# A change to a kernel

A Trainium2 kernel in Tile for eight cores. Each change is traced through the code before it is run; then its result is given, and at the end why.

## The inputs

From the reference program:

~~~python
D_MODEL = 1024
BATCH = 1
SEQ = 1024
DEPTH = 1
GDN_HEADS = 4
GDN_DK = 128
GDN_DV = 128
GDN_CONV = 4
GDN_CHUNK = 64
NSA_HEADS = 8
NSA_KV_HEADS = 2
NSA_DH = 64
CMP_BLOCK = 32
CMP_STRIDE = 16
CMP_HIDDEN = 256
SEL_BLOCK = 64
SEL_TOPK = 16
SEL_Q_BLOCK = 64
WINDOW = 512
WIN_Q_BLOCK = 128
FORCE_SCORE = 1e9
D_FF = 2816
FFN_CONV = 3
DN_ALPHA = (2 * DEPTH) ** 0.25
DN_BETA = (8 * DEPTH) ** -0.25
LN_EPS = 1e-5
RMS_EPS = 1e-6
GDN_QK = GDN_HEADS * GDN_DK
GDN_VW = GDN_HEADS * GDN_DV
NSA_QW = NSA_HEADS * NSA_DH
NSA_KVW = NSA_KV_HEADS * NSA_DH
IN_SIZES = (GDN_QK, GDN_QK, GDN_VW, GDN_VW, GDN_HEADS, GDN_HEADS,
            NSA_QW, NSA_KVW, NSA_KVW, NSA_KVW, NSA_KVW, NSA_KVW, NSA_KVW, 3 * NSA_HEADS,
            2 * D_MODEL)
D_IN = sum(IN_SIZES)
IN_SPLIT = [int(v) for v in np.cumsum(IN_SIZES)[:-1]]
kernel_name = "hybrid_gdn_nsa_convffn_deepnorm"
~~~

The reference program's inputs, by name, type and shape, before any split over the cores:

~~~text
x: bfloat16 [1, 1024, 1024]
w_in: bfloat16 [1, 1024, 5408]
gdn_conv_w: bfloat16 [1, 4, 1536]
gdn_a_log: bfloat16 [1, 4]
gdn_dt_bias: bfloat16 [1, 4]
gdn_norm_w: bfloat16 [1, 128]
cmp_pos_k: bfloat16 [1, 32, 64]
cmp_w1_k: bfloat16 [1, 2048, 256]
cmp_w2_k: bfloat16 [1, 256, 64]
cmp_pos_v: bfloat16 [1, 32, 64]
cmp_w1_v: bfloat16 [1, 2048, 256]
cmp_w2_v: bfloat16 [1, 256, 64]
w_branch_gdn: bfloat16 [1, 512, 1024]
w_branch_nsa: bfloat16 [1, 512, 1024]
w_out: bfloat16 [1, 1024, 1024]
ln1_g: bfloat16 [1, 1024]
ln1_b: bfloat16 [1, 1024]
w_up: bfloat16 [1, 1024, 5632]
ffn_conv_w: bfloat16 [1, 3, 5632]
w_down: bfloat16 [1, 2816, 1024]
ln2_g: bfloat16 [1, 1024]
ln2_b: bfloat16 [1, 1024]
~~~

## The kernel

This version passes the check below.

~~~python
import numpy as np
import ml_dtypes
import concourse.bass as bass
import concourse.tile as tile
from concourse import mybir
BF = mybir.dt.bfloat16
F32 = mybir.dt.float32
AF = mybir.ActivationFunctionType
ALU = mybir.AluOpType
AX = mybir.AxisListType
GROUPS = [list(range(8))]
NEG = -1e30
ALPHA = 2.0 ** 0.25
FG = [(0, 6), (6, 6), (12, 5), (17, 5)]
def input_shard_spec():
    return {}
def _consts():
    i = np.arange(128)
    P, C = i[:, None], i[None, :]
    ident = (P == C).astype(np.float32)
    half = (P // 64) == (C // 64)
    parts = {}
    parts["ident"] = ident
    parts["mcn"] = np.where(C > P, NEG, 0.0)
    parts["mct"] = np.where(C < P, NEG, 0.0)
    parts["mfn"] = np.where(C <= P, NEG, 0.0)
    parts["mft"] = np.where(P <= C, NEG, 0.0)
    q = np.arange(1024)
    n = np.arange(64)
    ok = (16 * n[None, :] + 31 <= q[:, None]) & (n[None, :] < 63)
    cn = np.where(ok, 0.0, NEG)
    parts["ccn"] = cn.reshape(8, 128, 64).transpose(1, 0, 2).reshape(128, 512)
    ct = np.full((128, 1024), NEG)
    ct[:64] = cn.T
    parts["cct"] = ct
    for lv in range(6):
        b = 1 << lv
        m = ((P // (2 * b)) == (C // (2 * b))) & ((C // b) % 2 == 1) & ((P // b) % 2 == 0) & half
        parts["lv%d" % lv] = m.astype(np.float32)
    parts["mean"] = np.full((128, 128), 1.0 / 1024)
    parts["rms"] = np.full((128, 2), 1.0 / 128)
    fl = np.ones((128, 16))
    fl[:, 0] = 0
    parts["flag"] = fl
    cb_off, cols, o = {}, [], 0
    for k, v in parts.items():
        cb_off[k] = (o, v.shape[1])
        cols.append(v)
        o += v.shape[1]
    cb = np.ascontiguousarray(np.concatenate(cols, 1)).astype(ml_dtypes.bfloat16)
    f = {}
    f["identf"] = ident
    f["cum"] = ((P <= C) & half).astype(np.float32)
    f["tot"] = half.astype(np.float32)
    f["p0"] = np.repeat((i < 64).astype(np.float32)[:, None], 128, 1)
    f["p1"] = np.repeat((i >= 64).astype(np.float32)[:, None], 128, 1)
    f["mq"] = np.where((P <= C) & half, 0.0, NEG)
    f["ma"] = np.where((P < C) & half, 0.0, NEG)
    f["hm"] = np.stack([(i < 64), (i >= 64)], 1).astype(np.float32)
    f["mhalf"] = np.full((128, 16), -0.5)
    cf_off, cols, o = {}, [], 0
    for k, v in f.items():
        cf_off[k] = (o, v.shape[1])
        cols.append(v)
        o += v.shape[1]
    cf = np.ascontiguousarray(np.concatenate(cols, 1)).astype(np.float32)
    return cb, cb_off, cf, cf_off
def kernel(tc, ins, outs, dbg=None):
    nc = tc.nc
    V, S, G, T = nc.vector, nc.scalar, nc.gpsimd, nc.tensor
    cb_np, cbo, cf_np, cfo = _consts()
    cb_d = nc.inline_tensor(cb_np)
    cf_d = nc.inline_tensor(cf_np)
    from contextlib import ExitStack
    st = ExitStack()
    with st:
        P = st.enter_context(tc.sbuf_pool(name="P", bufs=1))
        AR = st.enter_context(tc.sbuf_pool(name="AR", bufs=1))
        R = st.enter_context(tc.sbuf_pool(name="R", bufs=2))
        PA = st.enter_context(tc.psum_pool(name="PA", bufs=3))
        PN = st.enter_context(tc.psum_pool(name="PN", bufs=1))
        PB = st.enter_context(tc.psum_pool(name="PB", bufs=2))
        cur = [0]
        def arena(name, shape, dt, at=None):
            n = int(np.prod(shape[1:])) * (2 if dt == BF else 4)
            n = (n + 31) // 32 * 32
            if at is None:
                at = cur[0]
                cur[0] += n
            return AR.tile(shape, dt, name=name, offset=at)
        def pa(shape, dt=F32):
            return PA.tile(shape, dt, name="pa", tag="pa")
        def pn(shape, dt=F32):
            return PN.tile(shape, dt, name="pn", tag="pn")
        def pb(shape, dt=F32):
            return PB.tile(shape, dt, name="pb", tag="pb")
        pid_sp = nc.sync.partition_id()
        pid_v = nc.vector.partition_id()
        def col(off, size, mult, div=1):
            e = pid_sp if div == 1 else pid_sp // div
            return bass.ds(e * mult + off, size)
        NCB = cb_np.shape[1] - 128
        cb = P.tile([128, NCB], BF, name="cb")
        cf = P.tile([128, cf_np.shape[1]], F32, name="cf")
        idt = P.tile([128, 128], BF, name="idt")
        def CB(k):
            o, n = cbo[k]
            return cb[:, o - 128:o - 128 + n]
        def CF(k):
            o, n = cfo[k]
            return cf[:, o:o + n]
        ident = idt[:]
        wbr = arena("wbr", [128, 8, 1024], BF)
        wout = arena("wout", [128, 8, 1024], BF)
        gs_at = cur[0]
        gsrc = arena("gsrc", [128, 8, 3, 130], BF)
        gr_at = cur[0]
        grecv = arena("grecv", [128, 8, 3, 130], BF)
        og_at = cur[0]
        cur[0] += 2080
        or_at = cur[0]
        org = arena("org", [64, 8, 130], BF)
        cur[0] += 32
        va = arena("va", [128, 2, 8, 65], BF)
        gth = arena("gth", [128, 8, 3], F32)
        E0 = cur[0]
        wup = [None] * 4
        wt = arena("wt", [128, 8, 840], BF)
        wmix = arena("wmix", [128, 8, 256], BF)
        xT = arena("xT", [128, 8, 1026], BF)
        xs_at = cur[0]
        xs = arena("xs", [128, 8, 1024], BF)
        w1 = arena("w1", [128, 2, 16, 256], BF, at=xs_at)
        cur[0] = max(cur[0], E0 + 49152)
        E_end = cur[0]
        win = ins["w_in"]
        def ld(dst, src, eng=None):
            (eng or nc.sync).dma_start(out=dst, in_=src)
        def lw(c0, n, sl, dst=None):
            d = (wt if dst is None else dst)
            ld(d[:, :, c0:c0 + n], win[0, :, sl].rearrange("(k p) c -> p k c", p=128))
        xr = ins["x"][0].rearrange("(b p) d -> p b d", p=128)
        nc.scalar.dma_start(out=idt[:], in_=cb_d[:, 0:128])
        for i in range(4):
            ld(xs[:, 2 * i:2 * i + 2, :], xr[:, 2 * i:2 * i + 2, :], nc.scalar if i == 1 else nc.sync)
        lw(128, 128, col(512, 128, 128, 2))
        lw(0, 128, col(0, 128, 128, 2))
        lw(320, 64, col(1024, 64, 64))
        lw(256, 64, col(1536, 64, 64))
        cwq = P.tile([128, 4], BF, name="cwq")
        cwk = P.tile([128, 4], BF, name="cwk")
        cwv = P.tile([128, 4], BF, name="cwv")
        cw = ins["gdn_conv_w"]
        ld(cwq[:], cw[0, :, col(0, 128, 128, 2)].rearrange("j c -> c j"))
        ld(cwk[:], cw[0, :, col(512, 128, 128, 2)].rearrange("j c -> c j"))
        ld(cwv[64:128, :], cw[0, :, col(1024, 64, 64)].rearrange("j c -> c j"))
        lw(704, 64, col(2952, 64, 64, 4))
        lw(768, 64, col(3208, 64, 64, 4))
        lw(832, 1, col(2048, 1, 1, 2))
        lw(833, 1, col(2052, 1, 1, 2))
        lw(834, 3, col(3336, 3, 3))
        sc2 = P.tile([128, 2], BF, name="sc2")
        ld(sc2[:, 0:1], ins["gdn_a_log"][0:1, col(0, 1, 1, 2)].broadcast_to([128, 1]))
        ld(sc2[:, 1:2], ins["gdn_dt_bias"][0:1, col(0, 1, 1, 2)].broadcast_to([128, 1]))
        nw = P.tile([64, 1], BF, name="nw")
        ld(nw[:], ins["gdn_norm_w"][0:1, bass.ds((pid_sp % 2) * 64, 64)].rearrange("o c -> c o"))
        ld(cf[:], cf_d[:, :])
        lw(384, 64, col(2056, 64, 64))
        lw(448, 64, col(2824, 64, 64, 4))
        lw(512, 64, col(3080, 64, 64, 4))
        lw(576, 64, col(2568, 64, 64, 4))
        lw(640, 64, col(2696, 64, 64, 4))
        ld(cb[:], cb_d[:, 128:])
        lw(0, 128, col(3360, 128, 128), wmix)
        lw(128, 128, col(4384, 128, 128), wmix)
        w2 = P.tile([128, 2, 2, 128], BF, name="w2")
        G.memset(w2[:], 0.0)
        pe = P.tile([128, 2, 16], BF, name="pe")
        for i, sfx in enumerate("kv"):
            for par in range(2):
                ld(pe[par * 64:par * 64 + 64, i, :], ins["cmp_pos_" + sfx][0].rearrange("(l t) d -> t d l", t=2)[par])
            ld(w2[:, i, :, 0:64], ins["cmp_w2_" + sfx][0].rearrange("(k p) d -> p k d", p=128))
        def sl(n, o=0):
            return slice(o + n * 512, o + (n + 1) * 512)
        V.memset(xT[:, :, 0:2], 0.0)
        for b in range(8):
            p = pa([128, 8, 128], BF)
            for k in range(8):
                T.transpose(p[:, k, :], xs[:, b, k * 128:(k + 1) * 128], ident)
            dst = xT[:, :, 2 + b * 128:2 + (b + 1) * 128]
            if b % 2:
                S.copy(dst, p[:])
            else:
                V.tensor_copy(dst, p[:])
        for i, sfx in enumerate("kv"):
            ld(w1[:, i, :, :], ins["cmp_w1_" + sfx][0].rearrange("(l q) h -> q l h", q=128))
        frow = R.tile([66, 2, 128], BF, name="frow", tag="frow", bufs=1)
        ld(frow[:], ins["ffn_conv_w"][0].rearrange("j (t p) -> (j t) p", p=128).rearrange("(a q) p -> q a p", q=66))
        lrow = R.tile([8, 2, 128], BF, name="lrow", tag="lrow", bufs=1)
        ld(lrow[:, 0, :], ins["ln1_g"][0].rearrange("(t p) -> t p", p=128))
        ld(lrow[:, 1, :], ins["ln1_b"][0].rearrange("(t p) -> t p", p=128))
        for r in range(2):
            src = ins["w_branch_gdn" if r == 0 else "w_branch_nsa"][0].rearrange("(k p) c -> p k c", p=128)
            ld(wbr[:, r * 4:r * 4 + 4, :], src)
        ld(wout[:], ins["w_out"][0].rearrange("(k p) c -> p k c", p=128))
        wu = ins["w_up"][0].rearrange("(k p) c -> p k c", p=128)
        def ldup(g):
            t0, n = FG[g]
            for r in range(2):
                for h in range(2):
                    ld(wup[g][:, 4 * h:4 * h + 4, r, :],
                       wu[:, 4 * h:4 * h + 4, r * 2816 + t0 * 128:r * 2816 + (t0 + n) * 128])
        cwf = P.tile([128, 12], F32, name="cwf")
        V.memset(cwf[:], 0.0)
        V.tensor_copy(cwf[:, 0:4], cwq[:])
        V.tensor_copy(cwf[:, 4:8], cwk[:])
        V.tensor_copy(cwf[64:128, 8:12], cwv[64:128, :])
        nwf = P.tile([64, 1], F32, name="nwf")
        V.tensor_scalar(nwf[:], nw[:], 0.5, None, ALU.mult)
        scf = P.tile([128, 2], F32, name="scf")
        V.tensor_copy(scf[:], sc2[:])
        osg = arena("osg", [64, 8, 130], BF)
        G.memset(osg[:, 0, 0:2], 0.0)
        g1_at = cur[0]
        diag = arena("diag", [128, 12, 128], BF)
        for i in range(12):
            V.tensor_scalar(diag[:, i, :], ident, cwf[:, i:i + 1], None, ALU.mult)
        kp_at = cur[0]
        kpT = arena("kpT", [128, 1028], BF)
        qpT = arena("qpT", [128, 1028], BF)
        vp_at = cur[0]
        vpT = arena("vpT", [128, 1028], BF)
        V.memset(kpT[:, 0:3], 0.0)
        V.memset(qpT[:, 0:3], 0.0)
        G.memset(vpT[:], 0.0)
        G.memset(gsrc[:, 0, :, 0:2], 0.0)
        G.memset(gsrc[64:128, :, 2, :], 0.0)
        V.memset(va[:, :, :, 64:65], 1.0)
        N0 = E_end + 41408
        ncur = [N0]
        def arn(name, shape, dt):
            n = int(np.prod(shape[1:])) * (2 if dt == BF else 4)
            at = ncur[0]
            ncur[0] += (n + 31) // 32 * 32
            return AR.tile(shape, dt, name=name, offset=at)
        def two(eng_v, dst, src):
            if eng_v:
                V.tensor_copy(dst, src)
            else:
                S.copy(dst, src)
        def f4(shape):
            return R.tile(shape, F32, name="f4", tag="f4", bufs=4)
        def bc(t, n, m=8):
            return t.unsqueeze(2).broadcast_to([128, m, n])
        def bc4(a):
            return a.unsqueeze(1).broadcast_to([128, 4, 128])
        def proj(w, c0, evac, m=128):
            for n in range(2):
                p = pa([128, 512])
                for k in range(8):
                    T.matmul(p[0:m, :], w[:, k, c0:c0 + m], xT[:, k, 2 + n * 512:2 + (n + 1) * 512],
                             start=(k == 0), stop=(k == 7))
                evac(n, p)
        def projb(w, c0, evac, m=128):
            p = pb([128, 1024])
            for n in range(2):
                for k in range(8):
                    T.matmul(p[0:m, sl(n)], w[:, k, c0:c0 + m], xT[:, k, 2 + n * 512:2 + (n + 1) * 512],
                             start=(k == 0), stop=(k == 7))
                    if k % 2:
                        if k == 7:
                            evac(n, p[:, sl(n)])
                        yield 0.53
        def a2a(snd, rcv):
            with tc.collective(replica_groups=GROUPS, shared_outs=[rcv], sems=1) as cc:
                (r_,) = cc.sems
                cc.remote_dma_broadcast_einops(rcv, snd, remote_sem=r_, rearrange="R p S c -> S p R c")
                cc.wait_inc(r_, 16, acquire=[rcv])
        def exchange(src_rows, snd, rcv):
            p = pa([64, 8, 128], BF)
            for b in range(8):
                T.transpose(p[:, b, :], src_rows[:, b, :], ident)
            V.tensor_copy(snd[:, 0:4, 2:130], p[:, 0:4, :])
            S.copy(snd[:, 4:8, 2:130], p[:, 4:8, :])
            V.tensor_copy(snd[:, 1:8, 0:2], p[:, 0:7, 126:128])
            a2a(snd[:], rcv[:])
        ma_at = E_end + 67712
        def main():
            proj(wt, 128, lambda n, p: two(n, kpT[:, sl(n, 3)], p[:]))
            proj(wt, 0, lambda n, p: two(n, qpT[:, sl(n, 3)], p[:]))
            def ev_zv(n, p):
                S.copy(vpT[64:128, sl(n, 3)], p[64:128, :])
                th = f4([64, 512])
                S.activation(th[:], p[0:64, :], AF.Tanh, scale=0.5)
                V.scalar_tensor_tensor(th[:], th[:], 1.0, p[0:64, :], ALU.add, ALU.mult)
                G.tensor_scalar(gsrc[0:64, n * 4:n * 4 + 4, 2, 2:130],
                                th[:].rearrange("p (s c) -> p s c", s=4), nwf[:], None, ALU.mult)
            kq_at = cur[0]
            kqr = [arena("kqr%d" % i, [128, 8, 128], BF) for i in range(2)]
            ss = arena("ss", [128, 2, 8], F32)
            rn = arena("rn", [128, 2, 8], F32)
            def conv(i):
                src, d0, r = (kpT, 4, kqr[0]) if i == 0 else (qpT, 0, kqr[1])
                for hf in range(2):
                    hs = slice(4 * hf, 4 * hf + 4)
                    p = pa([128, 4, 128])
                    for b in range(4):
                        for j in range(4):
                            o = (hf * 4 + b) * 128 + j
                            T.matmul(p[:, b, :], src[:, o:o + 128], diag[:, d0 + j, :], start=(j == 0), stop=(j == 3))
                    th = f4([128, 4, 128])
                    S.activation(th[:], p[:], AF.Tanh, scale=0.5)
                    V.scalar_tensor_tensor(r[:, hs, :], th[:], 1.0, p[:], ALU.add, ALU.mult)
                    S.activation(th[:], r[:, hs, :], AF.Square)
                    V.tensor_reduce(ss[:, i, hs], th[:], AX.X, ALU.add)
                V.tensor_scalar(ss[:, i, :], ss[:, i, :], 4e-6, None, ALU.add)
                G.tensor_tensor(rn[:, i, :], ss[:, i, :], CF("mhalf")[:, 0:8], ALU.pow)
                if i:
                    V.tensor_scalar(rn[:, 1, :], rn[:, 1, :], 128.0 ** -0.5, None, ALU.mult)
            conv(0)
            sm = arena("sm", [128, 8, 5], F32)
            for b3 in range(0, 8, 3):
                nb = min(3, 8 - b3)
                p = pa([128, nb, 133])
                for b in range(nb):
                    bb = b3 + b
                    for k in range(8):
                        T.matmul(p[:, b, :], xT[:, k, 2 + bb * 128:2 + (bb + 1) * 128], wt[:, k, 704:837],
                                 start=(k == 0), stop=(k == 7))
                V.tensor_copy(sm[:, b3:b3 + nb, :], p[:, :, 128:133])
                S.copy(va[:, 0, b3:b3 + nb, 0:64], p[:, :, 0:64])
                S.copy(va[:, 1, b3:b3 + nb, 0:64], p[:, :, 64:128])
            conv(1)
            nea = P.tile([128, 1], F32, name="nea")
            S.activation(nea[:], scf[:, 0:1], AF.Exp)
            x2 = arena("x2", [128, 16], F32)
            V.tensor_scalar(x2[:, 0:8], sm[:, :, 1], scf[:, 1:2], None, ALU.add)
            V.tensor_scalar(x2[:, 8:16], sm[:, :, 0], -1.0, None, ALU.mult)
            ab = arena("ab", [128, 16], F32)
            V.tensor_scalar(ab[:], x2[:], -1.0, None, ALU.mult)
            V.tensor_tensor(ab[:], ab[:], x2[:], ALU.min)
            S.activation(ab[:], ab[:], AF.Exp)
            lnv = arena("lnv", [128, 16], F32)
            S.activation(lnv[:], ab[:], AF.Ln, bias=1.0)
            sp = arena("sp", [128, 16], F32)
            V.scalar_tensor_tensor(sp[:], x2[:], 0.0, lnv[:], ALU.max, ALU.add)
            gg = arena("gg", [128, 8], F32)
            V.tensor_scalar(gg[:], sp[:, 0:8], nea[:], -1.0, ALU.mult, ALU.mult)
            proj(wt, 256, ev_zv)
            pg = pa([128, 4, 8])
            for i, nm in enumerate(("cum", "tot", "p0", "p1")):
                T.matmul(pg[:, i, :], CF(nm), gg[:], start=True, stop=True)
            gq = arena("gq", [128, 6, 8], F32)
            V.tensor_copy(gq[:, 0:4, :], pg[:])
            V.tensor_scalar(gq[:, 4, :], sp[:, 8:16], -1.0, None, ALU.mult)
            V.tensor_tensor(gq[:, 5, :], gq[:, 0, :], gq[:, 4, :], ALU.add)
            V.tensor_tensor(gq[:, 1, :], gq[:, 1, :], gq[:, 0, :], ALU.subtract)
            ge = arena("ge", [128, 6, 8], F32)
            S.activation(ge[:], gq[:], AF.Exp)
            kdf = arena("kdf", [128, 8, 2], F32)
            V.tensor_tensor(kdf[:], ge[:, 1, :].unsqueeze(2).broadcast_to([128, 8, 2]),
                            CF("hm").unsqueeze(1).broadcast_to([128, 8, 2]), ALU.mult)
            vbf = arena("vbf", [128, 8], F32)
            V.tensor_scalar(vbf[:], ge[:, 4, :], 0.5, None, ALU.mult)
            S.activation(gth[:], sm[:, :, 2:5], AF.Tanh, scale=0.5)
            V.tensor_scalar(gth[:], gth[:], 0.5, 0.5, ALU.mult, ALU.add)
            kn = arena("kn", [128, 8, 128], BF)
            qn = arena("qn", [128, 8, 128], BF)
            kT_at = cur[0]
            kT = arena("kT", [128, 8, 2, 128], BF)
            kde = arena("kde", [128, 8, 2, 128], BF, at=kp_at)
            qd = arena("qd", [128, 8, 128], BF)
            kvb = arena("kvb", [128, 8, 192], BF)
            DT = []
            dt_at = cur[0]
            for i, (row, mk) in enumerate(((0, "mq"), (5, "ma"))):
                dst = (kn, qn)[i]
                V.tensor_tensor(dst[:], kqr[i][:], bc(rn[:, i, :], 128), ALU.mult)
                if i:
                    yield 1.0
                p = pa([128, 8, 128], BF)
                for b in range(8):
                    T.transpose(p[:, b, :], dst[:, b, :], ident)
                S.copy(kT[:, :, i, :], p[:])
                d = arena("dt%d" % i, [128, 8, 128], BF)
                for hf in range(2):
                    pr = pa([128, 4, 128])
                    e = f4([128, 4, 128])
                    for b in range(4):
                        bb = hf * 4 + b
                        T.transpose(pr[:, b, :], gq[:, row, bb:bb + 1].broadcast_to([128, 128]), CF("identf"))
                    for b in range(4):
                        bb = hf * 4 + b
                        V.scalar_tensor_tensor(e[:, b, :], pr[:, b, :], gq[:, 0, bb:bb + 1], CF(mk), ALU.subtract, ALU.add)
                    S.activation(d[:, hf * 4:hf * 4 + 4, :], e[:], AF.Exp)
                DT.append(d)
                yield 1.0
            pv = pa([128, 8, 64])
            for b in range(8):
                for j in range(4):
                    T.matmul(pv[:, b, :], vpT[:, b * 128 + j:b * 128 + j + 128], diag[:, 8 + j, 64:128],
                             start=(j == 0), stop=(j == 3))
            thv = f4([128, 8, 64])
            S.activation(thv[:], pv[:], AF.Tanh, scale=0.5)
            V.scalar_tensor_tensor(thv[:], thv[:], 1.0, pv[:], ALU.add, ALU.mult)
            AT = arena("AT", [128, 8, 128], BF)
            QT = arena("QT", [128, 8, 128], BF)
            for hf in range(4):
                p = pa([128, 2, 2, 128])
                for b in range(2):
                    bb = hf * 2 + b
                    T.matmul(p[:, b, :, :], kT[:, bb, 0, :], kT[:, bb, :, :], start=True, stop=True)
                hs = slice(hf * 2, hf * 2 + 2)
                V.tensor_tensor(AT[:, hs, :], p[:, :, 0, :], DT[1][:, hs, :], ALU.mult)
                V.tensor_tensor(QT[:, hs, :], p[:, :, 1, :], DT[0][:, hs, :], ALU.mult)
                yield 0.5
            for par in range(2):
                G.tensor_tensor(kde[:, :, par, :], kn[:], bc(kdf[:, :, par], 128), ALU.mult)
            G.tensor_tensor(qd[:], qn[:], bc(ge[:, 0, :], 128), ALU.mult)
            G.tensor_tensor(kvb[:, :, 128:192], thv[:], bc(vbf[:], 64), ALU.mult)
            V.tensor_tensor(kvb[:, :, 0:128], kn[:], bc(ge[:, 5, :], 128), ALU.mult)
            Tm = arena("Tm", [128, 8, 128], BF, at=kq_at)
            Um = arena("Um", [128, 8, 128], BF, at=kq_at + 2048)
            for lv in range(6):
                xbs = []
                for hf in range(2):
                    hs = slice(hf * 4, hf * 4 + 4)
                    mt = R.tile([128, 4, 128], BF, name="mt", tag="mt", bufs=3)
                    V.tensor_tensor(mt[:], AT[:, hs, :], bc4(CB("lv%d" % lv)), ALU.mult)
                    px = pa([128, 4, 128])
                    for b in range(4):
                        T.matmul(px[:, b, :], mt[:, b, :], ident if lv == 0 else Tm[:, hf * 4 + b, :],
                                 start=True, stop=True)
                    if lv == 0:
                        V.tensor_tensor(Um[:, hs, :], bc4(ident), mt[:], ALU.subtract)
                        V.tensor_tensor(Tm[:, hs, :], bc4(ident), px[:], ALU.subtract)
                    else:
                        xb = R.tile([128, 4, 128], BF, name="xb", tag="xb", bufs=3)
                        S.copy(xb[:], px[:])
                        xbs.append(xb)
                yield 0.6
                for hf, xb in enumerate(xbs):
                    hs = slice(hf * 4, hf * 4 + 4)
                    if lv < 5:
                        py = pa([128, 4, 128])
                        for b in range(4):
                            T.matmul(py[:, b, :], Um[:, hf * 4 + b, :], xb[:, b, :], start=True, stop=True)
                        V.tensor_tensor(Tm[:, hs, :], Tm[:, hs, :], py[:], ALU.subtract)
                    pz = pa([128, 4, 128])
                    for b in range(4):
                        T.matmul(pz[:, b, :], xb[:, b, :], Um[:, hf * 4 + b, :], start=True, stop=True)
                    V.tensor_tensor(Um[:, hs, :], Um[:, hs, :], pz[:], ALU.subtract)
                yield 0.8
            kcn = arena("kcn", [128, 8, 128], BF, at=dt_at)
            u0 = arena("u0", [128, 8, 64], BF, at=dt_at + 2048)
            PT = arena("PT", [128, 8, 2, 128], BF, at=kT_at)
            ET = arena("ET", [128, 8, 128], BF, at=g1_at)
            Sb = arena("Sb", [128, 16, 64], BF, at=vp_at)
            S32 = arena("S32", [128, 64], F32)
            ocg = arena("ocg", [128, 8, 64], BF)
            V.memset(Sb[:, 0, :], 0.0)
            def scan(n):
                b, par = n // 2, n % 2
                p = pa([128, 64])
                T.matmul(p[:], kde[:, b, par, :], u0[:, b, :], start=True, stop=(n == 0))
                if n == 0:
                    V.tensor_copy(Sb[:, 1, :], p[:])
                    V.tensor_copy(S32[:], p[:])
                else:
                    T.matmul(p[:], PT[:, b, par, :], Sb[:, n, :], start=False, stop=True)
                    V.scalar_tensor_tensor(Sb[:, n + 1, :], S32[:], ge[:, 2 + par, b:b + 1], p[:], ALU.mult, ALU.add)
                    V.scalar_tensor_tensor(S32[:], S32[:], ge[:, 2 + par, b:b + 1], p[:], ALU.mult, ALU.add)
            def prep1(j):
                p = pa([128, 2, 192])
                for b in range(2):
                    T.matmul(p[:, b, :], Um[:, j * 2 + b, :], kvb[:, j * 2 + b, :], start=True, stop=True)
                S.activation(kcn[:, 2 * j:2 * j + 2, :], p[:, :, 0:128], AF.Copy, scale=-1.0)
                S.copy(u0[:, 2 * j:2 * j + 2, :], p[:, :, 128:192])
            def prep2(j):
                p = pa([128, 2, 256])
                for b in range(2):
                    T.matmul(p[:, b, :], kcn[:, 2 * j + b, :], kde[:, 2 * j + b, :, :], start=True, stop=True)
                S.copy(PT[:, 2 * j:2 * j + 2, :, :], p[:].rearrange("p b (t c) -> p b t c", t=2))
                p = pa([128, 2, 128])
                for b in range(2):
                    bb = 2 * j + b
                    T.matmul(p[:, b, :], qd[:, bb, :], ident, start=True, stop=False)
                    T.matmul(p[:, b, :], kcn[:, bb, :], QT[:, bb, :], start=False, stop=True)
                S.copy(ET[:, 2 * j:2 * j + 2, :], p[:])
            def outp(j):
                po = pa([128, 2, 2, 64])
                for b in range(2):
                    bb = 2 * j + b
                    T.matmul(po[:, b, :, :], ET[:, bb, :], Sb[:, 2 * bb:2 * bb + 2, :], start=True, stop=False)
                    T.matmul(po[:, b, :, :], QT[:, bb, :], u0[:, bb, :].unsqueeze(1).broadcast_to([128, 2, 64]),
                             start=False, stop=True)
                S.copy(ocg[0:64, 2 * j:2 * j + 2, :], po[0:64, :, 0, :])
                S.copy(ocg[64:128, 2 * j:2 * j + 2, :], po[64:128, :, 1, :])
            prep1(0)
            yield 0.8
            prep2(0)
            yield 0.5
            for j in range(4):
                for n in range(4):
                    if 4 * j + n < 15:
                        scan(4 * j + n)
                    if j < 3 and n == 0:
                        prep1(j + 1)
                    if j < 3 and n == 2:
                        prep2(j + 1)
                    yield 0.5
                outp(j)
            yield 0.6
            exchange(ocg, osg, org)
            yield 5.0
            wup[2] = arena("wup2", [128, 8, 2, 640], BF, at=E_end)
            ldup(2)
            sq = arena("sq", [64, 8, 130], BF, at=gs_at + 4160)
            S.activation(sq[:], org[:], AF.Square)
            og = arena("og", [64, 8, 130], BF, at=og_at)
            V.tensor_tensor(og[:], org[:], grecv[0:64, :, 2, :], ALU.mult)
            pss = pa([128, 2, 4])
            for h in range(4):
                for c, lo, n in ((0, 2, 128), (1, 0, 2)):
                    for r in range(2):
                        T.matmul(pss[0:n, c, h:h + 1], sq[:, 2 * h + r, lo:lo + n], CB("rms")[0:64, 0:1],
                                 start=(r == 0), stop=(r == 1))
            rsr = P.tile([128, 2, 4], F32, name="rsr")
            G.memset(rsr[:], 1.0)
            V.tensor_scalar(rsr[:, 0, :], pss[:, 0, :], 1e-6, None, ALU.add)
            V.tensor_scalar(rsr[0:2, 1, :], pss[0:2, 1, :], 1e-6, None, ALU.add)
            G.tensor_tensor(rsr[:].rearrange("p a b -> p (a b)"), rsr[:].rearrange("p a b -> p (a b)"),
                            CF("mhalf")[:, 0:8], ALU.pow)
            oa = arena("oa", [128, 4, 130], BF, at=or_at)
            ogv = og[:].rearrange("p (h r) c -> p h r c", r=2)
            yield 3.0
            for hp in range(2):
                prs = pa([128, 2, 130])
                for h in range(2):
                    hh = 2 * hp + h
                    T.transpose(prs[:, h, 2:130], rsr[:, 0, hh:hh + 1].broadcast_to([128, 128]), CF("identf"))
                    T.transpose(prs[:, h, 0:2], rsr[0:2, 1, hh:hh + 1].broadcast_to([2, 128]), CF("identf")[0:2, 0:2])
                for r in range(2):
                    V.tensor_tensor(oa[r * 64:r * 64 + 64, 2 * hp:2 * hp + 2, :], prs[r * 64:r * 64 + 64, :, :],
                                    ogv[:, 2 * hp:2 * hp + 2, r, :], ALU.mult)
            yield 1.5
            ma = arena("ma", [128, 8, 130], BF, at=ma_at)
            held["ma"] = ma
            for m3 in range(0, 8, 3):
                nb = min(3, 8 - m3)
                p = pa([128, nb, 130])
                for m in range(nb):
                    for k in range(4):
                        T.matmul(p[:, m, :], wbr[:, k, (m3 + m) * 128:(m3 + m + 1) * 128], oa[:, k, :],
                                 start=(k == 0), stop=(k == 3))
                V.scalar_tensor_tensor(ma[:, m3:m3 + nb, :], grecv[:, m3:m3 + nb, 0, :], 1.0, p[:], ALU.add, ALU.mult)
                yield 1.0
        held = {}
        ocn = arn("ocn", [128, 8, 64], BF)
        def side():
            qm = arn("qm", [128, 1024], BF)
            qs = arn("qs", [128, 1024], BF)
            qw = arn("qw", [128, 1024], BF)
            qc = arn("qc", [128, 1024], BF)
            ksT = arn("ksT", [128, 1024], BF)
            kwT = arn("kwT", [128, 1024], BF)
            kst = arn("kst", [128, 2, 1056], BF)
            mxp = arn("mxp", [128, 24, 66], BF)
            G.memset(kst[:, :, 1016:1056], 0.0)
            G.memset(qm[64:65, :], 0.0)
            G.memset(ksT[64:65, :], 1.0)
            G.memset(kwT[64:65, :], 1.0)
            G.memset(mxp[:], 0.0)
            def ev_q(n, p):
                S.activation(qm[0:64, sl(n)], p[0:64, :], AF.Copy, scale=0.125)
                V.tensor_copy(ksT[0:64, sl(n)], p[64:128, :])
                for q_ in (qs, qw, qc):
                    V.tensor_copy(q_[0:64, sl(n)], qm[0:64, sl(n)])
            yield from projb(wt, 384, ev_q)
            def ev_w(n, p):
                S.copy(kwT[0:64, sl(n)], p[0:64, :])
                V.tensor_copy(kst[0:64, 0, sl(n)], p[64:128, :])
                if n == 0:
                    S.copy(kst[64:128, 0, 0:511], p[64:128, 1:512])
                else:
                    S.copy(kst[64:128, 0, 511:1023], p[64:128, :])
            yield from projb(wt, 512, ev_w)
            def ev_vc(n, p):
                V.tensor_copy(kst[0:64, 1, sl(n)], p[0:64, :])
                if n == 0:
                    S.copy(kst[64:128, 1, 0:511], p[0:64, 1:512])
                else:
                    S.copy(kst[64:128, 1, 511:1023], p[0:64, :])
            yield from projb(wt, 640, ev_vc, 64)
            def ev_mix(t):
                def f(n, p):
                    S.activation(gsrc[:, n * 4:n * 4 + 4, t, 2:130], p.rearrange("p (s c) -> p s c", s=4),
                                 AF.Tanh, scale=0.5)
                return f
            yield from projb(wmix, 0, ev_mix(0))
            yield from projb(wmix, 128, ev_mix(1))
            G.tensor_copy(gsrc[:, 1:8, :, 0:2], gsrc[:, 0:7, :, 128:130])
            V.tensor_copy(ax[:], xT[:, :, bass.ds(pid_v * 128, 130)])
            V.tensor_copy(flag[:], cb[:, bass.ds(pid_v + (cbo["flag"][0] - 128), 1)])
            a2a(gsrc[:].rearrange("p r t c -> p r (t c)"), grecv[:].rearrange("p r t c -> p r (t c)"))
            hid = arn("hid", [128, 2, 2, 64], BF)
            peb = arn("peb", [128, 4], F32)
            for i in range(2):
                p = pn([128, 2, 65])
                for m in range(2):
                    for l in range(16):
                        T.matmul(p[:, m, 64:65], w1[:, i, l, m * 128:(m + 1) * 128], pe[:, i, l:l + 1],
                                 start=(l == 0), stop=(l == 15))
                        if l % 8 == 7:
                            yield 0.4
                    for l in range(16):
                        T.matmul(p[:, m, 0:64], w1[:, i, l, m * 128:(m + 1) * 128],
                                 kst[:, i, 2 * l:2 * l + 1024].rearrange("p (n s) -> p n s", s=16)[:, :, 0],
                                 start=(l == 0), stop=(l == 15))
                        if l % 8 == 7 and not (m == 1 and l == 15):
                            yield 0.5
                V.tensor_copy(peb[:, 2 * i:2 * i + 2], p[:, :, 64])
                for m in range(2):
                    S.activation(hid[:, i, m, :], p[:, m, 0:64], AF.Gelu_apprx_tanh, bias=peb[:, i * 2 + m:i * 2 + m + 1])
            kca = arn("kca", [128, 128], BF)
            vca = arn("vca", [128, 65], BF)
            G.memset(kca[:], 0.0)
            G.memset(kca[64:65, :], 1.0)
            G.memset(vca[:], 0.0)
            G.memset(vca[:, 64:65], 1.0)
            wup[0] = arena("wup0", [128, 8, 2, 768], BF, at=E0)
            wup[1] = arena("wup1", [128, 8, 2, 768], BF, at=E0 + 24576)
            for g in range(2):
                ldup(g)
            def att_max(b, br):
                bs = slice(b * 128, (b + 1) * 128)
                k0 = 0 if br == 0 else max(0, b - 4)
                nt = b + 1 - k0
                kT_ = ksT if br == 0 else kwT
                far = br == 1 and b >= 4
                ps = pb([128, 1024])
                w = nt * 128
                for c in range(0, w, 512):
                    ce = min(w, c + 512)
                    has_d = c <= w - 128 < ce
                    has_f = far and c == 0
                    T.matmul(ps[:, c:ce], qm[0:65, bs], kT_[0:65, k0 * 128 + c:k0 * 128 + ce],
                             start=True, stop=not (has_d or has_f))
                    if has_f:
                        T.matmul(ps[:, 0:128], ident, CB("mfn"), start=False, stop=not has_d)
                    if has_d:
                        T.matmul(ps[:, w - 128:w], ident, CB("mcn"), start=False, stop=True)
                ix = b * 2 + br
                V.tensor_reduce(mxp[:, ix, 64:65], ps[:, 0:w], AX.X, ALU.max, negate=True)
                return 0.1 + w / 1900.0
            for b in range(3):
                for br in range(2):
                    yield att_max(b, br)
            p = pn([128, 64])
            for m in range(2):
                T.matmul(p[:], w2[:, 0, m, :], hid[:, 0, m, :], start=(m == 0), stop=(m == 1))
            V.tensor_copy(kca[0:64, 0:64], p[0:64, :])
            p = pn([64, 64])
            for m in range(2):
                T.matmul(p[:], hid[:, 1, m, :], w2[:, 1, m, 0:64], start=(m == 0), stop=(m == 1))
            V.tensor_copy(vca[0:64, 0:64], p[:])
            for br in range(2):
                yield att_max(3, br)
            pc = pn([128, 8, 64])
            for b in range(8):
                T.matmul(pc[:, b, :], qm[0:65, b * 128:(b + 1) * 128], kca[0:65, 0:64], start=True, stop=True)
            sct = arn("sct", [128, 8, 64], F32)
            V.tensor_tensor(sct[:], pc[:], CB("ccn").rearrange("p (b n) -> p b n", b=8), ALU.add)
            mxc = arn("mxc", [128, 8], F32)
            V.tensor_reduce(mxc[:], sct[:], AX.X, ALU.max, negate=True)
            V.tensor_scalar(mxp[:, 16:24, 64], mxc[:], 1e20, None, ALU.min)
            yield 0.5
            for br in range(2):
                yield att_max(4, br)
            def rows(h):
                ptr = pn([65, 2, 4, 128], BF)
                for br, qa in enumerate((qs, qw)):
                    for b in range(4):
                        T.transpose(ptr[:, br, b, :], mxp[:, (4 * h + b) * 2 + br, 0:65], ident)
                    V.tensor_copy(qa[64:65, sl(h)], ptr[64:65, br, :, :].rearrange("p b c -> p (b c)"))
            rows(0)
            yield 0.4
            for br in range(2):
                yield att_max(5, br)
            pt = pn([65, 8, 128], BF)
            for b in range(8):
                T.transpose(pt[:, b, :], mxp[:, 16 + b, 0:65], ident)
            V.tensor_copy(qc[64:65, :], pt[64:65, :, :].rearrange("p b c -> p (b c)"))
            yield 0.4
            for b in (6, 7):
                for br in range(2):
                    yield att_max(b, br)
            pcT = arn("pcT", [128, 1024], BF)
            pp = pb([128, 1024])
            for n in range(2):
                T.matmul(pp[:, sl(n)], kca[0:65, :], qc[0:65, sl(n)], start=True, stop=False)
                T.matmul(pp[:, sl(n)], ident, CB("cct")[:, sl(n)], start=False, stop=True)
                if n:
                    S.activation(pcT[:], pp[:], AF.Exp)
                yield 0.5
            def att_exp(b, br):
                bs = slice(b * 128, (b + 1) * 128)
                k0 = 0 if br == 0 else max(0, b - 4)
                nt = b + 1 - k0
                kT_, qa = (ksT, qs) if br == 0 else (kwT, qw)
                far = br == 1 and b >= 4
                w = nt * 128
                ps = pb([128, 1024])
                for t in range(nt):
                    kt = k0 + t
                    msk = "mct" if kt == b else ("mft" if (far and t == 0) else None)
                    ts_ = slice(t * 128, (t + 1) * 128)
                    T.matmul(ps[:, ts_], kT_[0:65, kt * 128:(kt + 1) * 128], qa[0:65, bs],
                             start=True, stop=msk is None)
                    if msk:
                        T.matmul(ps[:, ts_], ident, CB(msk), start=False, stop=True)
                if br == 0:
                    pT = R.tile([128, 1024], BF, name="pT", tag="pT", bufs=3)
                else:
                    pT = R.tile([128, 640], BF, name="pW", tag="pW", bufs=3)
                S.activation(pT[:, 0:w], ps[:, 0:w], AF.Exp)
                return (pT, k0, nt), 0.1 + w / 1700.0
            def att_out(g, pTs):
                po = pn([128, 2, 3, 65])
                for i in range(2):
                    b = 2 * g + i
                    T.matmul(po[:, i, 0, :], pcT[:, b * 128:(b + 1) * 128], vca[:], start=True, stop=True)
                    for br in range(2):
                        pT, k0, nt = pTs[2 * i + br]
                        for t in range(nt):
                            T.matmul(po[:, i, 1 + br, :], pT[:, t * 128:(t + 1) * 128], va[:, br, k0 + t, :],
                                     start=(t == 0), stop=(t == nt - 1))
                rc = R.tile([128, 2, 3], F32, name="rc", tag="rc", bufs=2)
                V.tensor_scalar(rc[:], po[:, :, :, 64], 1e-30, None, ALU.max)
                V.reciprocal(rc[:], rc[:])
                V.tensor_tensor(rc[:], rc[:], gth[:, 2 * g:2 * g + 2, :], ALU.mult)
                ot = R.tile([128, 2, 3, 64], F32, name="ot", tag="ot", bufs=1)
                V.tensor_tensor(ot[:], po[:, :, :, 0:64], rc[:].unsqueeze(3).broadcast_to([128, 2, 3, 64]), ALU.mult)
                V.tensor_tensor(ot[:, :, 0, :], ot[:, :, 0, :], ot[:, :, 1, :], ALU.add)
                V.tensor_tensor(ocn[:, 2 * g:2 * g + 2, :], ot[:, :, 0, :], ot[:, :, 2, :], ALU.add)
            prev = None
            for g in range(4):
                cur_ = []
                for i in range(2):
                    for br in range(2):
                        if g == 2 and i == 0 and br == 0:
                            rows(1)
                        r_, t_ = att_exp(2 * g + i, br)
                        cur_.append(r_)
                        if prev is not None and i == 0 and br == 0:
                            att_out(g - 1, prev)
                        yield t_
                prev = cur_
            att_out(3, prev)
        ax = P.tile([128, 8, 130], BF, name="ax")
        flag = P.tile([128, 1], F32, name="flag")
        with tc.manual_schedule(engines={mybir.EngineType.PE}):
            side_it = side()
            def fill(t):
                while t > 0:
                    try:
                        t -= next(side_it)
                    except StopIteration:
                        return
            for t in main():
                fill(t)
            for _ in side_it:
                pass
        osn = arena("osn", [64, 8, 130], BF)
        assert cur[0] <= N0, cur[0] - E_end
        assert ncur[0] <= ma_at, ncur[0] - E_end
        G.memset(osn[:, 0, 0:2], 0.0)
        orn = arena("orn", [64, 8, 130], BF, at=gs_at + 2080)
        exchange(ocn, osn, orn)
        wup[3] = arena("wup3", [128, 8, 2, 640], BF, at=E_end + 20480)
        ldup(3)
        lx = E_end + 40960
        cur[0] = lx
        class QP:
            def tile(self, shape, dt, name):
                return arena(name, shape, dt)
        Q = QP()
        ma = held["ma"]
        ob = arena("ob", [128, 4, 130], BF, at=or_at + 1056)
        orv = orn[:].rearrange("p (h r) c -> p h r c", r=2)
        for r in range(2):
            two(r, ob[r * 64:r * 64 + 64, :, :], orv[:, :, r, :])
        mxt = [Q.tile([128, 3, 130], BF, name="mxt%d" % i) for i in range(2)]
        cur[0] = max(cur[0], lx + 12288)
        mx = Q.tile([128, 8, 130], BF, name="mx")
        for i, m3 in enumerate((0, 3, 6)):
            nb = min(3, 8 - m3)
            p = pa([128, nb, 130])
            for m in range(nb):
                for k in range(4):
                    T.matmul(p[:, m, :], wbr[:, 4 + k, (m3 + m) * 128:(m3 + m + 1) * 128], ob[:, k, :],
                             start=(k == 0), stop=(k == 3))
            t = mxt[i % 2]
            V.scalar_tensor_tensor(t[:, 0:nb, :], grecv[:, m3:m3 + nb, 1, :], 1.0, p[:], ALU.add, ALU.mult)
            V.tensor_tensor(mx[:, m3:m3 + nb, :], t[:, 0:nb, :], ma[:, m3:m3 + nb, :], ALU.add)
        rr = Q.tile([128, 8, 130], F32, name="rr")
        rb = Q.tile([128, 2, 8, 130], BF, name="rb")
        pm = PB.tile([128, 2, 512], F32, name="pm", tag="pb")
        for m in range(8):
            ms = slice(m * 128, (m + 1) * 128)
            p = pa([128, 130])
            for k in range(8):
                T.matmul(p[:], wout[:, k, ms], mx[:, k, :], start=(k == 0), stop=(k == 7))
            V.scalar_tensor_tensor(rr[:, m, :], p[:], 0.5 / ALPHA, ax[:, m, :], ALU.mult, ALU.add)
            S.copy(rb[:, 0, m, :], rr[:, m, :])
            S.activation(rb[:, 1, m, :], rr[:, m, :], AF.Square)
        for s_ in range(2):
            for k in range(8):
                T.matmul(pm[:, s_, 0:130], CB("mean"), rb[:, s_, k, :], start=(k == 0), stop=(k == 7))
        mu = Q.tile([128, 130], F32, name="mu")
        sd = Q.tile([128, 130], F32, name="sd")
        V.tensor_copy(mu[:], pm[:, 0, 0:130])
        V.tensor_tensor(sd[:], mu[:], mu[:], ALU.mult)
        V.tensor_tensor(sd[:], pm[:, 1, 0:130], sd[:], ALU.subtract)
        V.tensor_scalar(sd[:], sd[:], 0.0, 1e-5 / ALPHA ** 2, ALU.max, ALU.add)
        S.activation(sd[:], sd[:], AF.Sqrt)
        hT = Q.tile([128, 8, 130], BF, name="hT")
        for q in range(2):
            V.tensor_tensor(rr[:, 4 * q:4 * q + 4, :], rr[:, 4 * q:4 * q + 4, :],
                            mu[:].unsqueeze(1).broadcast_to([128, 4, 130]), ALU.subtract)
        V.reciprocal(sd[:], sd[:])
        wdn2 = arena("wdn2", [128, 6, 1024], BF, at=lx)
        wdn = arena("wdn", [128, 16, 1024], BF, at=0)
        wd = ins["w_down"][0].rearrange("(k p) c -> p k c", p=128)
        for c in range(0, 16, 4):
            ld(wdn[:, c:c + 4, :], wd[:, c:c + 4, :])
        for c in (0, 3):
            ld(wdn2[:, c:c + 3, :], wd[:, 16 + c:19 + c, :])
        fcwf = P.tile([128, 132], F32, name="fcwf")
        p = pa([128, 2, 66], BF)
        for a in range(2):
            T.transpose(p[:, a, :], frow[:, a, :], ident[0:66, 0:66])
        V.tensor_copy(fcwf[:], p[:].rearrange("p a q -> p (a q)"))
        for j in range(3):
            V.tensor_scalar(fcwf[:, j * 44 + 22:j * 44 + 44], fcwf[:, j * 44 + 22:j * 44 + 44], 0.5 / ALPHA, None, ALU.mult)
        lnf = P.tile([128, 2, 8], F32, name="lnf")
        p = pa([128, 2, 8], BF)
        for a in range(2):
            T.transpose(p[:, a, :], lrow[:, a, :], ident[0:8, 0:8])
        V.tensor_copy(lnf[:], p[:])
        for q in range(2):
            V.tensor_tensor(rr[:, 4 * q:4 * q + 4, :], rr[:, 4 * q:4 * q + 4, :],
                            sd[:].unsqueeze(1).broadcast_to([128, 4, 130]), ALU.mult)
            for k in range(4 * q, 4 * q + 4):
                if k % 2:
                    S.activation(hT[:, k, :], rr[:, k, :], AF.Identity, scale=lnf[:, 0, k:k + 1], bias=lnf[:, 1, k:k + 1])
                else:
                    V.tensor_scalar(hT[:, k, :], rr[:, k, :], lnf[:, 0, k:k + 1], lnf[:, 1, k:k + 1], ALU.mult, ALU.add)
            V.tensor_scalar(hT[:, 4 * q:4 * q + 4, 0:2], hT[:, 4 * q:4 * q + 4, 0:2], flag[:], None, ALU.mult)
        y = PB.tile([128, 1024], F32, name="y", tag="pb")
        gT = arena("gT", [128, 22, 128], BF, at=gr_at)
        cvs = [arena("cv%d" % i, [128, 128], F32, at=gs_at + 512 * i) for i in range(6)]
        ths = [arena("fth%d" % i, [128, 128], F32, at=gs_at + 512 * (6 + i)) for i in range(3)]
        ci = 0
        def down(k):
            for hlf in range(2):
                hs = slice(hlf * 512, hlf * 512 + 512)
                T.matmul(y[:, hs], gT[:, k, :], wdn[:, k, hs] if k < 16 else wdn2[:, k - 16, hs],
                         start=(k == 0), stop=(k == 21))
                if k == 0:
                    for m in range(4 * hlf, 4 * hlf + 4):
                        T.matmul(y[:, m * 128:(m + 1) * 128], hT[:, m, 2:130], ident, start=False, stop=False)
        for g in range(4):
            t0, n = FG[g]
            for t in range(n):
                cv = []
                for r in range(2):
                    p = pa([128, 130])
                    for k in range(8):
                        T.matmul(p[:], wup[g][:, k, r, t * 128:(t + 1) * 128], hT[:, k, :], start=(k == 0), stop=(k == 7))
                    f = r * 22 + t0 + t
                    c = cvs[ci % 6]
                    ci += 1
                    S.activation(c[:], p[:, 0:128], AF.Copy, scale=fcwf[:, f:f + 1])
                    V.scalar_tensor_tensor(c[:], p[:, 1:129], fcwf[:, 44 + f:45 + f], c[:], ALU.mult, ALU.add)
                    V.scalar_tensor_tensor(c[:], p[:, 2:130], fcwf[:, 88 + f:89 + f], c[:], ALU.mult, ALU.add)
                    cv.append(c)
                th = ths[(t0 + t) % 3]
                S.activation(th[:], cv[0][:], AF.Tanh, scale=0.5)
                V.scalar_tensor_tensor(th[:], th[:], 1.0, cv[0][:], ALU.add, ALU.mult)
                G.tensor_tensor(gT[:, t0 + t, :], th[:], cv[1][:], ALU.mult)
                if t0 + t >= 2:
                    down(t0 + t - 2)
        down(20)
        down(21)
        cur[0] = E0
        ln2 = Q.tile([128, 2, 1024], BF, name="ln2")
        ld(ln2[:, 0, :], ins["ln2_g"][0:1, :].broadcast_to([128, 1024]))
        ld(ln2[:, 1, :], ins["ln2_b"][0:1, :].broadcast_to([128, 1024]))
        yn = Q.tile([128, 1024], BF, name="yn")
        bst = Q.tile([128, 2, 6], F32, name="bst")
        for i in range(2):
            V.bn_stats(bst[:, i, :], y[:, i * 512:(i + 1) * 512])
        mv = Q.tile([128, 2], F32, name="mv")
        V.bn_aggr(mv[:], bst[:])
        V.tensor_scalar(mv[:, 1:2], mv[:, 1:2], 1e-5 / ALPHA ** 2, None, ALU.add)
        rsd = Q.tile([128, 2], F32, name="rsd")
        G.tensor_tensor(rsd[:, 0:1], mv[:, 1:2], CF("mhalf")[:, 0:1], ALU.pow)
        V.scalar_tensor_tensor(rsd[:, 1:2], mv[:, 0:1], -1.0, rsd[:, 0:1], ALU.mult, ALU.mult)
        fo = Q.tile([128, 2, 512], BF, name="fo")
        fall = arena("fall", [128, 2, 8, 512], BF, at=E0 + 24576)
        outr = outs[0][0].rearrange("(r p) (h d) -> p h r d", p=128, h=2)
        for hlf in range(2):
            hs = slice(hlf * 512, hlf * 512 + 512)
            if hlf == 0:
                V.tensor_scalar(yn[:, hs], y[:, hs], mv[:, 0:1], rsd[:, 0:1], ALU.subtract, ALU.mult)
            else:
                S.activation(yn[:, hs], y[:, hs], AF.Identity, scale=rsd[:, 0:1], bias=rsd[:, 1:2])
            V.tensor_tensor(yn[:, hs], yn[:, hs], ln2[:, 0, hs], ALU.mult)
            V.tensor_tensor(fo[:, hlf, :], yn[:, hs], ln2[:, 1, hs], ALU.add)
            with tc.collective(replica_groups=GROUPS, shared_outs=[fall[:, hlf, :, :]], sems=1) as cc:
                (r3,) = cc.sems
                cc.remote_dma_broadcast_einops(fall[:, hlf, :, :], fo[:, hlf, :], remote_sem=r3, repeat="R p c -> S p R c")
                cc.wait_inc(r3, 16, acquire=[fall[:, hlf, :, :]])
            nc.sync.dma_start(out=outr[:, hlf, :, :], in_=fall[:, hlf, :, :])
~~~

## The check

Each version is built for the chip and then run in the instruction-level simulator with its race detector on. The run must end, and the outputs must be finite and agree with the reference within bounds. A version can fail by a data race, a semaphore race, a deadlock, NaN or inf, wrong values, a read of memory that it has not written, or a refusal by the build. The simulator fills memory that was never written with NaN and refuses most reads of bytes that still belong to an earlier tile. Tile gives a tile its slot at its first write; tiles of one tag take their slots in the order in which the code first writes them, while other ready work may be reordered; a deadlock over slots is found when the kernel is built.

## Change 1, to the kernel above

~~~diff
--- before.py
+++ after.py
@@ -3,6 +3,8 @@
 import concourse.bass as bass
 import concourse.tile as tile
 from concourse import mybir
+from concourse.libnrt import PhysicalAddress
+from concourse.replica_groups import get_dma_mask_from_physical, logical_to_physical_core_id
 BF = mybir.dt.bfloat16
 F32 = mybir.dt.float32
 AF = mybir.ActivationFunctionType
@@ -918,8 +920,19 @@
                 S.activation(yn[:, hs], y[:, hs], AF.Identity, scale=rsd[:, 0:1], bias=rsd[:, 1:2])
             V.tensor_tensor(yn[:, hs], yn[:, hs], ln2[:, 0, hs], ALU.mult)
             V.tensor_tensor(fo[:, hlf, :], yn[:, hs], ln2[:, 1, hs], ALU.add)
-            with tc.collective(replica_groups=GROUPS, shared_outs=[fall[:, hlf, :, :]], sems=1) as cc:
-                (r3,) = cc.sems
-                cc.remote_dma_broadcast_einops(fall[:, hlf, :, :], fo[:, hlf, :], remote_sem=r3, repeat="R p c -> S p R c")
-                cc.wait_inc(r3, 16, acquire=[fall[:, hlf, :, :]])
-            nc.sync.dma_start(out=outr[:, hlf, :, :], in_=fall[:, hlf, :, :])
+        halves = [fall[:, h, :, :] for h in range(2)]
+        with tc.collective(replica_groups=GROUPS, shared_outs=halves, sems=2) as cc:
+            for arm in tc.SwitchCoreId([mybir.EngineType.Pool]):
+                me = arm.logical % 8
+                core = [logical_to_physical_core_id(arm.logical - me + r, arm.node_id_4, trn_type="TRN2") for r in range(8)]
+                root = PhysicalAddress.from_phys(core[0], node_id=arm.node_id_4)
+                masks = [get_dma_mask_from_physical(c, core[0]) for c in core]
+                for h in range(2):
+                    cc.remote_dma(fall[:, h, me, :], fo[:, h, :], remote_sem=cc.sems[h], pid=root.pnc,
+                                  routing_id=root.rid, dma_engine_mask=masks[me])
+                if me == 0:
+                    for h in range(2):
+                        cc.wait_inc(cc.sems[h], sum(bin(m).count("1") for m in masks), acquire=[halves[h]])
+        with tc.If(pid_sp == 0):
+            for h in range(2):
+                nc.sync.dma_start(out=outr[:, h, :, :], in_=fall[:, h, :, :])
~~~

### Trace

1. The diff in order.
 - Two imports: `PhysicalAddress`, `get_dma_mask_from_physical`, `logical_to_physical_core_id`.
 - The per-half collective and the per-half `nc.sync.dma_start` leave the `hlf` loop. With them go one semaphore `r3` per half, `wait_inc(r3, 16, ...)` and the unconditional store to `outr`.
 - One collective with `sems=2` and `shared_outs=halves` is added after the loop. Its body is a switch over core ids on Pool. Each arm issues two `cc.remote_dma` from `fo` to slot `me` of `fall` on the root. Only the arm with `me == 0` waits.
 - The store to `outr` moves under `tc.If(pid_sp == 0)`.

2. Shapes and indices. `fall` is [128, 2, 8, 512] BF, so `fall[:, h, me, :]` is [128, 512], as is `fo[:, h, :]`. For `me`=0, h=0 the destination starts at byte 0 of the tile. For `me`=3, h=1 it starts at (8+3)*1024 = 11264. For `me`=7, h=1 it covers 15360 to 16384, the last byte of the tile. The sixteen destinations are disjoint. On a source core, `fo` half h is written by `V.tensor_tensor(fo[:, hlf, :], ...)`, and both halves precede the collective in program order. The operands fit.

3. Where `fall` lies. It is placed at `E0 + 24576`, 16384 bytes, and ends at E0+40960. That lies inside `wup1` (E0+24576 to E0+49152), last read by the matmuls of group 1. The `Q` tiles start at E0: `ln2` 4096 bytes, `yn` 2048, then small tiles and `fo` 2048, so they end below E0+24576. Could a fast core's write land while the root still reads `wup[1]`? The collective declares both halves as `shared_outs`, which names the bytes that peers write. The language text says that collectives have ready signals for which peers wait. The root also cannot produce its own `y` before group 1 is finished, but a peer's progress says nothing about the root. The ready signal therefore has to carry this edge, and `shared_outs=halves` is the line that asks for it.

4. Semaphore values. In the old form eight sources met `wait_inc(r3, 16, ...)` on each core, two increments a source. The new wait is `sum(bin(m).count("1") for m in masks)`, the total of engines used by all eight sources toward `core[0]`. Source `me` sends with `dma_engine_mask=masks[me]`, the same list entry. If each mask engine posts one increment, the sum is exactly what arrives at the root, whether the popcounts are 2 each (16) or differ. The root counts itself: arm 0 also issues a DMA with `masks[0]`. Nothing suggests a missing source.

5. Could the two halves fill each other's count? Half 0 increments `cc.sems[0]` and half 1 `cc.sems[1]`. The Trainium skill's page on DMA warns that two transfers in flight on one semaphore can satisfy a partial wait. Here each wait is for the full total of its own semaphore, so the eight sources sharing one semaphore all have to land before it passes.

6. Could a core hang? In arm 0 both DMAs are issued before the waits, so the root's own increment does not sit behind its wait. Arms 1 to 7 issue two sends and contain no `wait_inc`. No increments arrive at their semaphores, and no wait on them is written in their arms. Whether the builder accepts a wait in only one arm is not decided by the printed lines. No printed cycle exists.

7. Addresses. `me = arm.logical % 8` and `core` is the list of eight physical ids of the group, starting at `arm.logical - me`. For logical 0 to 7 the base is 0, and entry r is core r. `root` comes from `core[0]`, with `pid=root.pnc` and `routing_id=root.rid`. `core`, `root` and `masks` are ordinary Python values, computed separately in each arm. The destination partitions and columns are the same SBUF offset on every core, since all cores run one allocation. No operand is in PSUM.

8. The final load on the root. `nc.sync.dma_start(out=outr[:, h, :, :], in_=fall[:, h, :, :])` reads slots 0 to 7 of half h. Who wrote them? Core r wrote slot r, with `acquire=[halves[h]]` attaching the wait to that half. On core 0 all 16 slots are filled, and `outr` covers 8*128 rows by 2*512 columns, the whole output.

9. The final store on cores 1 to 7. Previously every core received all eight slots through `repeat="R p c -> S p R c"` and stored the full output unconditionally. Now `pid_sp` is 1 to 7 there and the `tc.If` body is skipped. Does any other line write `outs`? `outr` is the only view of `outs[0]`, and these are its only writes. So on seven of the eight cores the output tensor is never written. Memory never written holds NaN by the statement of the check.

10. Does the skipped read hide an uninitialised `fall`? On cores 1 to 7 `fall` receives nothing, but the load that would read it sits in the same skipped body. No stale read follows there.

11. Weighing. The riskiest new access, the remote writes into the root's `fall`, is covered by `shared_outs=halves` and by the matched mask count. The remaining fact is the output of cores 1 to 7, unwritten on every schedule. If the outputs of all cores are compared, they contain NaN. If only core 0's is taken, the result is complete. The check says that the outputs must be finite without naming a core, and the replaced code deliberately gave every core the full result. The forecast leans to NaN in the outputs of the other cores, with a substantial chance of a pass through core 0 alone.

Verdict before the run: it produces NaN or inf (chance of passing: 45 in 100).

### Result

The version passed the check.

## Why change 1 passed

A near version read memory that it had not written, or went out of bounds:

~~~text
concourse.bass_interp.WorkerFailure: Worker process crashed during simulation: 2 (exit code 1), 4 (exit code 1), 8 (exit code 1)
Worker 2 raised RuntimeError: Attempt to read data for sbuf tensor fall_2773 (id: 187) accessed memory that's potentially conflicting with
- wup1_1368 (line 92, id: 121)
(The other workers' errors are in this exception's `raised`, and on stderr.)
~~~

From that version to this one:

~~~diff
--- before.py
+++ after.py
@@ -934,4 +934,5 @@
                     for h in range(2):
                         cc.wait_inc(cc.sems[h], sum(bin(m).count("1") for m in masks), acquire=[halves[h]])
-        for h in range(2):
-            nc.sync.dma_start(out=outr[:, h, :, :], in_=fall[:, h, :, :])
+        with tc.If(pid_sp == 0):
+            for h in range(2):
+                nc.sync.dma_start(out=outr[:, h, :, :], in_=fall[:, h, :, :])
~~~

The change could most easily have broken at the read of `fall` on cores that receive nothing. All eight arms send to `core[0]`, so on the other cores nothing writes `fall`, and only the arm with `me == 0` announces a count with `acquire=[halves[h]]`. The deciding line is `with tc.If(pid_sp == 0):`, which keeps `nc.sync.dma_start(out=outr[:, h, :, :], in_=fall[:, h, :, :])` off those cores.

The near version differs only there. Its store ran on every core, and worker 2 was refused a read of `fall` because the bytes conflict with `wup1`. `fall` sits at `E0 + 24576`, 16384 bytes, inside `wup1` (E0+24576 to E0+49152), so those bytes still belonged to the weight tile. The rule comes from the check's text and the message: most reads of bytes that still belong to an earlier tile are refused.

On core 0 the read of `fall` follows the join. `cc.wait_inc` only declares a count, and a dependent after the join waits for the largest total over the arms, here the sum over `masks`, so all eight slots of each half have landed. The join pads the other arms up to that total, so cores 1 to 7, where no increment arrives, are not left waiting. The pass shows that outputs left unwritten on cores 1 to 7 do not fail this check; likely only core 0's result is compared.

On a chip. No chip run of this version is shown, and a pass in the simulator leaves that open.

The trace in hindsight. Step 9 found the right fact, that seven cores never write `outs`, and step 11 leaned from it to NaN. Step 11 did allow that only core 0's output might be taken, but it gave more weight to a check that judges every core's output. The printed text names no core, while `with tc.If(pid_sp == 0):` together with sends only to `core[0]` prints a deliberate gather to one core; that made the pass the better reading, though the text does not prove it.

Step 6 treated the root's wait as one that executes after its sends; `wait_inc` executes nothing here and delays this core's later reads and writes of `halves[h]`. Step 6 also left open whether a wait in only one arm is accepted; it is, because the join evens out the totals. Step 8 then credited `acquire` without saying how a load outside the arm is held: as a dependent after the join, it waits for the largest total over the arms. Step 10 was correct and named the very read that the near version makes, but it was treated as an aside rather than as the reason for the guard. Step 3 rightly placed `fall` inside `wup1`. The arithmetic of steps 2, 3 and 4 stands.

To carry over. When a broadcast to all cores becomes a gather to one, check that every later read of the receive buffer is confined to the core that receives, and establish which core's output is judged before calling the others' silence a fault.
